# A change to a kernel

A Trainium2 kernel in raw Bass. Each change is traced through the code before it is run; then its result is given, and at the end why.

## The inputs

From the reference program:

~~~python
D_MODEL = 1024
BATCH = 1
SEQ = 128
DEPTH = 1
DEC_BATCH = 1
DEC_SEQ = 1024
PAST_LEN = 128
F32 = jnp.float32
GRID_W = 64
EPS = 1e-6
NEG = -1e30
M_HEADS = 4
M_WIDTH = D_MODEL // 2
M_DH = M_WIDTH // M_HEADS
M_CHUNK = 64
A_HEADS = 8
A_KV = 2
A_REP = A_HEADS // A_KV
A_DH = (D_MODEL // 2) // A_HEADS
WINDOW = 128
BLOCK = 128
ROPE_BASE = 10000.0
IN_SIZES = (M_WIDTH, M_WIDTH, M_WIDTH, M_WIDTH, 4 * M_HEADS, A_HEADS * A_DH, A_KV * A_DH, A_KV * A_DH)
IN_COLS = 4 * M_WIDTH + 4 * M_HEADS + (A_HEADS + 2 * A_KV) * A_DH
N_KEYS = 128
N_EXPERTS = N_KEYS * N_KEYS
P_HEADS = 8
P_DKEY = 256
P_HALF = P_DKEY // 2
P_TOPK = 16
P_TOKBLK = 128
kernel_name = 'hybrid_mlstm_swa_peer_diffusion_step'
_drawn_inputs = setup_inputs
def setup_inputs(seed: int = 0) -> dict:
    key = jax.random.key(seed)
    ks = jax.random.split(key, 28)
    def nrm(k, shape, s=1.0):
        return (s * jax.random.normal(k, shape)).astype(F32)
    gate_base = jnp.tile(jnp.repeat(jnp.array([0.0, 3.0], F32), M_HEADS), 2)
    return {
        'x_prompt': nrm(ks[0], (BATCH, SEQ, D_MODEL)),
        'x_sample': nrm(ks[1], (DEC_BATCH, DEC_SEQ, D_MODEL)),
        'c': nrm(ks[2], (DEC_BATCH, D_MODEL)),
        'cache_attn_k': nrm(ks[3], (DEC_BATCH, DEPTH, PAST_LEN, A_KV, A_DH)),
        'cache_attn_v': nrm(ks[4], (DEC_BATCH, DEPTH, PAST_LEN, A_KV, A_DH)),
        'state_mlstm_C': nrm(ks[5], (DEC_BATCH, DEPTH, 2, M_HEADS, M_DH, M_DH)),
        'state_mlstm_n': nrm(ks[6], (DEC_BATCH, DEPTH, 2, M_HEADS, M_DH)),
        'state_mlstm_m': nrm(ks[7], (DEC_BATCH, DEPTH, 2, M_HEADS)),
        'c_ctx': nrm(ks[8], (D_MODEL,)),
        'w_ada': nrm(ks[9], (DEPTH, D_MODEL, 6 * D_MODEL), D_MODEL ** -0.5),
        'b_ada': nrm(ks[10], (DEPTH, 6 * D_MODEL), 0.01),
        'norm1_g': 1.0 + nrm(ks[11], (DEPTH, D_MODEL), 0.05),
        'norm2_g': 1.0 + nrm(ks[12], (DEPTH, D_MODEL), 0.05),
        'w_in': nrm(ks[13], (DEPTH, D_MODEL, IN_COLS), D_MODEL ** -0.5),
        'b_gates': gate_base + nrm(ks[14], (DEPTH, 4 * M_HEADS), 0.5),
        'mh_norm_g': 1.0 + nrm(ks[15], (DEPTH, M_WIDTH), 0.05),
        'q_norm_g': 1.0 + nrm(ks[16], (DEPTH, A_DH), 0.05),
        'k_norm_g': 1.0 + nrm(ks[17], (DEPTH, A_DH), 0.05),
        'sink_logits': nrm(ks[18], (DEPTH, A_HEADS)),
        'w_out': nrm(ks[19], (DEPTH, D_MODEL, D_MODEL), D_MODEL ** -0.5),
        'peer_w_q': nrm(ks[20], (DEPTH, D_MODEL, P_HEADS * P_DKEY), D_MODEL ** -0.5),
        'peer_sub_a': nrm(ks[21], (DEPTH, N_KEYS, P_HALF), P_HALF ** -0.5),
        'peer_sub_b': nrm(ks[22], (DEPTH, N_KEYS, P_HALF), P_HALF ** -0.5),
        'peer_u': nrm(ks[23], (DEPTH, N_EXPERTS, D_MODEL), D_MODEL ** -0.5),
        'peer_v': nrm(ks[24], (DEPTH, N_EXPERTS, D_MODEL), P_HEADS ** -0.5),
    }
def setup_inputs(seed=0):
    import zlib
    import numpy as np
    out = dict(_drawn_inputs(seed))
    spreads = {}
    factors = {'state_mlstm_C': 5.638,
     'state_mlstm_n': 8.0,
     'state_mlstm_m': 8.0,
     'mh_norm_g': 3.198,
     'q_norm_g': 7.988,
     'sink_logits': 44.354}
    for name, (base, spread) in spreads.items():
        noise = np.random.default_rng([zlib.crc32(name.encode()), seed]).standard_normal(out[name].shape)
        drawn = base * np.exp(spread * noise) if base else spread * noise
        out[name] = __import__('jax').numpy.asarray(drawn.astype(out[name].dtype))
    for name, factor in factors.items():
        out[name] = (out[name] * factor).astype(out[name].dtype)
    return out
~~~

## The kernel

This version passes the check below. Parts that the changes do not touch are left out, as marked.

~~~python
from contextlib import ExitStack
from itertools import chain, repeat
import numpy as np
import concourse.bass as bass
from concourse import mybir
ALU = mybir.AluOpType
ACT = mybir.ActivationFunctionType
AX = mybir.AxisListType
F32 = mybir.dt.float32
U32 = mybir.dt.uint32
P = 128
D = 1024
KD = D // P
TILES = 9
COND = 2
MH, MW = 4, 512
AH, AKV, ADH = 8, 2, 64
QKH = AH + AKV
PH, TOPK = 8, 16
SLOTS = PH * TOPK
GROUP = 8
NSIDE = 2 * PH
# ... lines 23 to 31 left out
class Count:
    def __init__(self, eng, sem, per=0, t=0, tick=None):
        self.eng, self.sem, self.base, self.k, self.tick = eng, sem, t * per, 0, tick
    def link(self, ins):
        self.k += 1
        ins.then_inc(self.sem, 1)
        self.eng.wait_ge(self.sem, self.base + self.k)
        if self.tick is not None:
            self.eng.sem_inc(self.tick, 1)
def conditioning(nc, g, io):
# ... lines 42 to 44 left out
    with ExitStack() as ctx:
        def sb(name, shape, dt=F32):
            return ctx.enter_context(nc.sbuf_tensor(name, shape, dt))
        def sem(name):
            return ctx.enter_context(nc.semaphore(name))
# ... lines 50 to 57 left out
        ss = sb("ada_ss", [P, TILES])
# ... lines 59 to 78 left out
        with nc.Block() as block:
            @block.sync
            def _(sp):
# ... lines 82 to 93 left out
            def _(act):
# ... lines 95 to 97 left out
                act.activation(silu[:], cond[:], ACT.Exp, scale=-1.0).then_inc(s_exp, 1)
                for i in range(TILES):
                    act.wait_ge(s_x[i % 2], 16 * (i // 2 + 1))
                    act.activation(sq[:], xt[:, i % 2, :], ACT.Square, accum_out=ss[:, i:i + 1]).then_inc(s_sq, 1)
# ... lines 102 to 107 left out
            def _(pool):
# ... lines 109 to 125 left out
            def _(pe):
# ... lines 127 to 154 left out
            def _(dve):
# ... lines 156 to 160 left out
                dve.tensor_tensor(silu[:], silu[:], cond[:], ALU.mult).then_inc(s_silu, 1)
                for j in range(RING):
                    dve.sem_inc(s_free[j], 1)
                with dve.Fori(0, NCH // RING) as r:
                    for j in range(RING):
                        dve.wait_ge(s_mm, r * RING + (j + 1))
                        o = r * (RING * CH) + j * CH
                        dve.tensor_tensor(mod[:, bass.ds(o, CH)], acc[j][0:COND, :], mod[:, bass.ds(o, CH)],
                                          ALU.add).then_inc(s_free[j], 1)
                dve.wait_ge(s_sq, TILES)
                dve.tensor_scalar(g.rstd[:], ss[:], 1.0 / D, EPS, ALU.mult, ALU.add).then_inc(s_ms, 1)
# ... lines 172 to 187 left out
def project_in(nc, g, io):
    with ExitStack() as ctx:
        def sb(name, shape, dt=F32):
            return ctx.enter_context(nc.sbuf_tensor(name, shape, dt))
        def sem(name):
            return ctx.enter_context(nc.semaphore(name))
        def psum(name):
            return ctx.enter_context(nc.psum_tensor(name, [P, 512], F32))
# ... lines 196 to 198 left out
        heads = sb("in_heads", [P, QKH * ADH + AKV * ADH + 4 * MH])
# ... lines 200 to 205 left out
        gates = sb("in_gates", [P, P])
# ... lines 207 to 224 left out
        s_mid = sem("in_dve_chain")
# ... lines 226 to 241 left out
        with nc.Block() as block:
            @block.sync
            def _(sp):
# ... lines 245 to 257 left out
            def _(pool):
                pool.memset(gates[:], 0.0).then_inc(s_small, 1)
                def tile(t):
                    pool.wait_ge(s_x, t * 16 + 16)
                    pool.tensor_tensor(xn[:], xn[:], g.rstd[:, bass.ds(t, 1)].to_broadcast([P, D]),
                                       ALU.mult).then_inc(s_xn, 1)
                    pool.wait_ge(s_normed, t + 1)
                    pool.sem_inc(g.s_tick, 1)
                    src = heads[:, 0:QKH * ADH].rearrange("p (h s c) -> p h s c", s=2, c=ADH // 4)
                    dst = turned[:].rearrange("p (h s c) -> p h s c", s=2, c=ADH // 4)
                    pool.tensor_copy(dst[:, :, 0, :], src[:, :, 1, :])
                    pool.tensor_copy(dst[:, :, 1, :], src[:, :, 0, :]).then_inc(s_swap, 1)
# ... lines 270 to 273 left out
            def _(pe):
                pe.wait_ge(g.s_w_in, 16 * KD)
                def tile(t, first=False):
# ... lines 277 to 312 left out
                    pe.transpose(akTp[:, 2 * P:3 * P], gates[:], g.ident[:]).then_inc(s_attT, 1)
# ... lines 314 to 317 left out
            def _(act):
                def tile(t, cnd, first=False):
                    act.wait_ge(s_xT, t + 1)
                    if not first:
                        act.wait_ge(s_z, t * 6)
                    for k in range(4, KD):
                        last = act.activation(hT[:, k, :], xTp[1][:, (k - 4) * P:(k - 3) * P], ACT.Identity,
                                              bias=g.shift[:, 0, k, cnd:cnd + 1], scale=g.scale[:, 0, k, cnd:cnd + 1])
                    last.then_inc(s_hT1, 1)
                    act.wait_ge(s_rt_in, t + 1)
                    act.activation(rms[:], rms[:], ACT.Sqrt).then_inc(s_rt, 1)
                    act.wait_ge(s_z, t * 6 + 3)
                    if not first:
                        act.wait_ge(s_qkT, t * 2)
                        act.wait_ge(s_kv_out, t * 16)
                    act.activation(q[:], zp[2][:], ACT.Copy, scale=float(P) ** -0.5).then_inc(s_za, 1)
                    act.wait_ge(s_z, t * 6 + 4)
                    act.activation(kv[:, 0:MW], zp[0][:], ACT.Copy).then_inc(s_za, 1)
                    act.wait_ge(s_z, t * 6 + 5)
                    act.activation(kv[:, MW:2 * MW], zp[1][:], ACT.Copy).then_inc(s_za, 1)
                    act.wait_ge(s_z, t * 6 + 6)
                    act.activation(g.mo[:, t, :], zp[2][:], ACT.Copy).then_inc(s_za, 1)
                    act.wait_ge(s_za, t * 4 + 3)
                    act.dma_start(g.kv_dram[t], kv[:]).then_inc(s_kv_out, 16)
                    if not first:
                        act.wait_ge(s_qkT_out, t * 16)
                        act.wait_ge(s_aqT_out, t * 16)
                    for i in range(2):
                        act.wait_ge(s_qkT, t * 2 + (i + 1))
                        act.activation(qkT[:, i * MW:(i + 1) * MW], xTp[i][:], ACT.Copy).then_inc(s_qkTe, 1)
                    act.wait_ge(s_qkTe, t * 2 + 2)
                    act.dma_start(g.qkT_dram[t], qkT[:]).then_inc(s_qkT_out, 16)
                    act.wait_ge(s_attT, t + 1)
                    act.activation(aqT[:], aqTp[:], ACT.Copy).then_inc(s_aqTe, 1)
                    act.wait_ge(s_aqTe, t + 1)
                    act.dma_start(g.aqT_dram[t], aqT[:]).then_inc(s_aqT_out, 16)
# ... lines 354 to 360 left out
            def _(dve):
# ... lines 362 to 365 left out
                def tile(t, cnd, first=False):
# ... lines 367 to 379 left out
                    dve.tensor_copy(heads[:, 0:NQ], zp[0][:]).then_inc(s_zd, 1)
                    dve.wait_ge(s_z, t * 6 + 2)
                    dve.tensor_copy(heads[:, NQ:NQ + REST], zp[1][:, 0:REST]).then_inc(s_zd, 1)
# ... lines 383 to 386 left out
                    dve.tensor_scalar(rms[:], rms[:], 1.0 / ADH, EPS, ALU.mult, ALU.add).then_inc(s_rt_in, 1)
# ... lines 388 to 390 left out
                    dve.tensor_tensor(heads[:, 0:NK], heads[:, 0:NK], g10[:], ALU.mult).then_inc(s_normed, 1)
                    dve.wait_ge(s_normed, t + 1)
                    if first:
                        dve.tensor_copy(g.new_kv[:], heads[:, NQ:NQ + 2 * AKV * ADH]).then_inc(g.s_new_kv, 1)
# ... lines 395 to 409 left out
                    dve.tensor_tensor(gv, heads[:, NK + AKV * ADH:].rearrange("p (a r) -> p a r", a=4),
                                      bg[:].rearrange("p (a r) -> p a r", a=4), ALU.add).then_inc(s_att, 1)
# ... lines 412 to 419 left out
def mlstm(nc, g, io):
    ROW = TILES * P
    with ExitStack() as ctx:
        def sb(name, shape, dt=F32):
            return ctx.enter_context(nc.sbuf_tensor(name, shape, dt))
        def sem(name):
            return ctx.enter_context(nc.semaphore(name))
        def psum(name, shape):
            return ctx.enter_context(nc.psum_tensor(name, shape, F32))
# ... lines 429 to 476 left out
        s_mid = sem("ml_dve_chain")
# ... lines 478 to 480 left out
        with nc.Block() as block:
# ... lines 482 to 484 left out
            def _(sp):
# ... lines 486 to 488 left out
                def load(t, first=False):
                    for d in range(2):
                        ti = tiles(t)[d]
                        if not first:
                            sp.wait_ge(s_o, t * 4 - 2 + 2 * d)
                            sp.wait_ge(s_gk, t * 2 - 1 + d)
                            sp.sem_inc(g.s_tick, 1)
# ... lines 496 to 510 left out
            def _(act):
                for d in range(2):
                    act.wait_ge(s_dve, 2 + d)
                    act.activation(cum[d][:], cum[d][:], ACT.Exp, scale=-1.0).then_inc(s_exp, 1)
                    act.wait_ge(s_exp, d + 1)
                    act.activation(cum[d][:], cum[d][:], ACT.Ln, bias=1.0).then_inc(s_ln, 1)
                def step(t, first=False):
                    for d in range(2):
# ... lines 519 to 525 left out
                        act.activation(cols[d][:, 4, :], misc[:, P:P + MH], ACT.Exp).then_inc(s_cols, 1)
# ... lines 527 to 542 left out
            def _(pool):
# ... lines 544 to 548 left out
                def step(t, first=False):
                    for d in range(2):
                        u = t * 2 + d
                        if not first:
                            pool.wait_ge(s_col, u - 1)
                            pool.sem_inc(g.s_tick, 1)
                        pool.tensor_copy(rfix[d][:], rows[d][:, bass.ds(tiles(t)[d] * P, P)]).then_inc(s_r, 1)
                    for d in range(2):
# ... lines 557 to 561 left out
                        pool.tensor_tensor(gk[d][:], kk[d][:], cols[d][:, 3, :].unsqueeze(2).to_broadcast([P, MH, P]),
                                           ALU.mult).then_inc(s_gk, 1)
# ... lines 564 to 567 left out
            def _(pe):
# ... lines 569 to 626 left out
            def _(dve):
# ... lines 628 to 638 left out
                for d in range(2):
# ... lines 640 to 666 left out
                    dve.tensor_tensor(chunks(rows[d][96:96 + MH, :]), chunks(rows[d][0:MH, :]), last_negM,
                                      ALU.add).then_inc(s_rows, 1)
                def step(t, state, first=False):
                    for d in range(2):
# ... lines 671 to 677 left out
                        dve.tensor_tensor(sT[d][:], qkP[:], ew[d][:], ALU.mult).then_inc(s_s, 1)
                        for p in range(2):
                            dve.wait_ge(s_c, u * 2 + (p + 1))
                            dve.wait_ge(s_cols, u + 1)
                            for j in range(2):
                                h = 2 * p + j
                                dve.scalar_tensor_tensor(state[d][:, h, :], state[d][:, h, :], cols[d][:, 4, h:h + 1],
                                                         cP[:, j, 0:C1], ALU.mult, ALU.add).then_inc(s_cn, 1)
# ... lines 686 to 688 left out
                            dve.tensor_tensor(nv, nv, oP[p][:, :, 0:C1], ALU.add).then_inc(s_n, 1)
# ... lines 690 to 693 left out
                        dve.tensor_tensor(g.h_dir[d][:, ti, :].rearrange("p (h n) -> p h n", h=MH), num[d][:, :, 0:P],
                                          den[d][:].unsqueeze(2).to_broadcast([P, MH, P]), ALU.mult).then_inc(s_h, 1)
# ... lines 696 to 698 left out
def attend(nc, g, io):
    with ExitStack() as ctx:
        def sb(name, shape, dt=F32):
            return ctx.enter_context(nc.sbuf_tensor(name, shape, dt))
        def sem(name):
            return ctx.enter_context(nc.semaphore(name))
        def psum(name):
            return ctx.enter_context(nc.psum_tensor(name, [P, 512], F32))
# ... lines 707 to 730 left out
        ss = sb("at_ss", [P, 1])
# ... lines 732 to 780 left out
        def interleave(t, front, tail):
            work = iter(()) if isinstance(t, int) and t == 0 else tail
# ... lines 783 to 792 left out
        with nc.Block() as block:
            @block.sync
            def _(sp):
# ... lines 796 to 816 left out
            def _(pool):
                pool.wait_ge(s_small, 64)
                def tile(t, first=False):
                    c = Count(pool, s_pool, POOLS, t)
                    if not first:
                        pool.wait_ge(s_mixm, t)
                        pool.wait_ge(s_sc, t * AH)
                    pool.tensor_copy(kw[:], g.akT[:, :, bass.ds(t * P, 3 * P)]).then_inc(s_kw, 1)
                    c.link(pool.tensor_tensor(hs[:], g.h_dir[0][:, t, :], g.h_dir[1][:, t, :], ALU.add))
                    pool.tensor_tensor(hq[:], hs[:], hs[:], ALU.mult).then_inc(s_hs, 1)
                    pool.wait_ge(s_hr, t + 1)
                    hv = hs[:].rearrange("p (h n) -> p h n", h=MH)
                    c.link(pool.tensor_tensor(hv, hv, hr[:].unsqueeze(2).to_broadcast([P, MH, P]), ALU.mult))
                    c.link(pool.tensor_tensor(hs[:], hs[:], mhg[:], ALU.mult))
                    if not first:
                        pool.wait_ge(s_mT, t)
                    pool.tensor_tensor(mix[:, 0:MW], hs[:], sg[:], ALU.mult).then_inc(s_mixm, 1)
# ... lines 834 to 837 left out
            def _(pe):
                def front(t, work):
# ... lines 840 to 849 left out
                    def turn(h):
                        pe.wait_ge(s_p, t * AH + (h + 1))
                        if not (first and h < 2):
                            pe.wait_ge(s_pT, t * AH + (h - 1))
                        for j in range(4):
                            mm = pe.transpose(tP[h % 2][:, j * P:(j + 1) * P], p[h % 2][:, j * P:(j + 1) * P], g.ident[:])
                        mm.then_inc(s_pTp, 1)
# ... lines 857 to 869 left out
                    for h in range(AH):
# ... lines 871 to 875 left out
                        if h in (0, 1, 2, 6):
                            next(work, None)
                    values(AH - 1)
                def tail(t, cnd):
                    first = isinstance(t, int) and t == 0
# ... lines 881 to 885 left out
                    for k in range(KD):
# ... lines 887 to 889 left out
                    if first:
                        pe.wait_ge(s_wo, 16 * KD)
                    pe.wait_ge(s_mTa, t + 1)
                    pe.wait_ge(s_mTd, t + 1)
                    for half in range(2):
                        for k in range(KD):
                            mm = pe.matmul(uP[2 - 2 * half][:], mixT[:, k, :], w_out[:, k, half * 512:(half + 1) * 512],
                                           start=(k == 0), stop=(k == KD - 1))
# ... lines 898 to 900 left out
                    for k in range(KD):
# ... lines 902 to 906 left out
                    for k in range(KD):
# ... lines 908 to 912 left out
            def _(act):
                def front(t, work):
                    first = isinstance(t, int) and t == 0
                    if not first:
                        act.wait_ge(s_mixm, t)
                    act.activation(sg[:], g.mo[:, t, :], ACT.Exp, scale=-1.0).then_inc(s_sge, 1)
                    def weigh(h):
# ... lines 920 to 922 left out
                        act.activation(p[h % 2][:], s[h % 2][:], ACT.Exp, bias=nmx[:, h:h + 1],
                                       accum_out=rs[:, h:h + 1]).then_inc(s_p, 1)
                    weigh(0)
                    for h in range(AH):
# ... lines 927 to 932 left out
                        if h in (0, 4, 5):
                            next(work, None)
# ... lines 935 to 938 left out
                    act.activation(es[:], es[:], ACT.Exp).then_inc(s_es, 1)
                def tail(t, cnd):
                    first = isinstance(t, int) and t == 0
# ... lines 942 to 947 left out
                    act.activation(xn[:], x1[:], ACT.Square, accum_out=ss[:]).then_inc(s_sq, 1)
                    yield
                    act.wait_ge(s_ms, t + 1)
                    act.activation(ss[:], ss[:], ACT.Sqrt).then_inc(s_rt, 1)
                    yield
                    act.wait_ge(s_xT, t + 1)
                    for k in range(4, KD):
                        last = act.activation(h2T[:, k, :], uP[2][:, (k - 4) * P:(k - 3) * P], ACT.Identity,
                                              bias=g.shift[:, 1, k, cnd:cnd + 1], scale=g.scale[:, 1, k, cnd:cnd + 1])
# ... lines 957 to 968 left out
            def _(dve):
                def front(t, work):
                    first = isinstance(t, int) and t == 0
                    c = Count(dve, s_front, FRONT, t)
                    dve.wait_ge(s_hs, t + 1)
                    c.link(dve.tensor_reduce(hr[:], hq[:].rearrange("p (h n) -> p h n", h=MH), AX.X, ALU.add))
                    dve.tensor_scalar(hr[:], hr[:], 1.0 / P, EPS, ALU.mult, ALU.add).then_inc(s_hm, 1)
                    dve.wait_ge(s_q, t * 32 + 32)
                    for h in range(AH):
# ... lines 978 to 980 left out
                        dve.sem_inc(g.s_tick, 1)
                        dve.tensor_tensor_reduce(out=s[h % 2][:], in0=sP[h % 2][:], in1=mask[:], scale=float(ADH) ** -0.5,
                                                 scalar=sink[:, h:h + 1], op0=ALU.add, op1=ALU.max,
                                                 accum_out=mxs[:, h:h + 1]).then_inc(s_s, 1)
                        dve.wait_ge(s_s, t * AH + (h + 1))
                        dve.tensor_scalar(nmx[:, h:h + 1], mxs[:, h:h + 1], -1.0, None, ALU.mult).then_inc(s_nm, 1)
                        if h == 1:
                            dve.wait_ge(s_sge, t + 1)
                            c.link(dve.tensor_scalar(sg[:], sg[:], 1.0, None, ALU.add))
                            c.link(dve.reciprocal(sg[:], sg[:]))
                        if h in (0, 3, 5, 6):
                            next(work, None)
# ... lines 993 to 995 left out
                    dve.tensor_tensor(es[:], sink[:], nmx[:], ALU.add).then_inc(s_dif, 1)
                    dve.wait_ge(s_hrt, t + 1)
                    dve.reciprocal(hr[:], hr[:]).then_inc(s_hr, 1)
                    next(work, None)
                    dve.wait_ge(s_es, t + 1)
                    dve.wait_ge(s_p, t * AH + AH)
                    c.link(dve.tensor_tensor(es[:], es[:], rs[:], ALU.add))
                    c.link(dve.reciprocal(es[:], es[:]))
# ... lines 1004 to 1006 left out
                    dve.tensor_tensor(mix[:, MW:D].rearrange("p (h n) -> p h n", h=AH),
                                      aP[:].rearrange("p (h n) -> p h n", h=AH),
                                      es[:].unsqueeze(2).to_broadcast([P, AH, ADH]), ALU.mult).then_inc(s_mixa, 1)
                def tail(t, cnd):
                    first = isinstance(t, int) and t == 0
                    c = Count(dve, s_tail, TAIL, t)
# ... lines 1013 to 1018 left out
                    for half in range(2):
                        hc = slice(half * 512, (half + 1) * 512)
                        dve.wait_ge(s_wo_mm, t * 2 + (half + 1))
                        c.link(dve.tensor_tensor(x1[:, hc], uP[2 - 2 * half][:], g.gate1[:, cnd, hc], ALU.mult))
                        dve.tensor_tensor(x1[:, hc], x1[:, hc], x[:, hc], ALU.add).then_inc(s_x1, 1)
                    yield
                    dve.wait_ge(s_sq, t + 1)
                    dve.tensor_scalar(ss[:], ss[:], 1.0 / D, EPS, ALU.mult, ALU.add).then_inc(s_ms, 1)
                    yield
                    dve.wait_ge(s_rt, t + 1)
                    c.link(dve.reciprocal(ss[:], ss[:]))
                    dve.tensor_scalar(xn[:], x1[:], ss[:], None, ALU.mult).then_inc(s_xn, 1)
# ... lines 1031 to 1034 left out
                    for k in range(4):
                        last = dve.tensor_scalar(h2T[:, k, :], uP[1][:, k * P:(k + 1) * P], g.scale[:, 1, k, cnd:cnd + 1],
                                                 g.shift[:, 1, k, cnd:cnd + 1], ALU.mult, ALU.add)
# ... lines 1038 to 1043 left out
def peer(nc, g, io):
    PAIR = 2 * GROUP
    TURNS = SLOTS // PAIR
    NG = NSIDE // 4
    LINKS = NG * 4 + 1 + 2 * 4 + 13
    BATCH = 2
    NB = PAIR // BATCH
    LOW = -3.0e38
    with ExitStack() as ctx:
        def sb(name, shape, dt=F32):
            return ctx.enter_context(nc.sbuf_tensor(name, shape, dt))
        def sem(name):
            return ctx.enter_context(nc.semaphore(name))
        w_q = sb("pe_w_q", [P, KD, 2 * D])
        subT = sb("pe_subT", [P, 2, P])
        h2T = sb("pe_h2T", [P, KD, P])
# ... lines 1060 to 1062 left out
        val = sb("pe_val", [P, NSIDE, TOPK])
        idx = sb("pe_idx", [P, NSIDE, TOPK], U32)
        idf = sb("pe_idf", [P, NSIDE, TOPK])
        cand = sb("pe_cand", [P, PH, TOPK * TOPK])
        crest = rest[:].rearrange("p (h s) k -> p h (s k)", s=2)
        top = sb("pe_top", [P, PH, TOPK])
        pos = sb("pe_pos", [P, PH, TOPK], U32)
        psel = sb("pe_pos_part", [P, 2, SLOTS], U32)
        pself = sb("pe_pos_partf", [P, 2, SLOTS])
        iota = sb("pe_iota", [P, TOPK])
        ab = sb("pe_ab", [P, 2, SLOTS])
        gsum = sb("pe_gsum", [P, PH])
        gex = sb("pe_gexp", [P, PH, TOPK])
# ... lines 1076 to 1082 left out
        dot = sb("pe_dot", [P, PAIR])
        gelu = sb("pe_gelu", [P, PAIR])
        w = sb("pe_w", [P, PAIR])
        diag = sb("pe_diag", [P, GROUP, P])
        zero = sb("pe_zero", [P, 512])
# ... lines 1088 to 1094 stand in the diff
        s_c = sem("pe_scores_done")
# ... lines 1096 to 1101 stand in the diff
        s_g = [sem(f"pe_fetched{i}") for i in range(GROUP)]
        s_idx = sem("pe_fetch_idx_ready")
        s_h = sem("pe_h2_in")
        s_x = sem("pe_x1_in")
        s_dot = sem("pe_dot_ready")
# ... lines 1107 to 1112 left out
        s_out = sem("pe_out_ready")
        s_st = sem("pe_stored")
        with nc.Block() as block:
            @block.sync
            def _(sp):
# ... lines 1118 to 1125 stand in the diff
                    sp.wait_ge(s_dot, t * SLOTS + SLOTS)
                    sp.dma_start(h2[:], g.h2_dram[t + 1]).then_inc(s_h, 16)
                    sp.wait_ge(s_out, t + 1)
                    sp.dma_start(io.y[t], x1[:]).then_inc(s_st, 16)
                    sp.wait_ge(s_st, t * 16 + 16)
                    sp.dma_start(x1[:], g.x1_dram[t + 1]).then_inc(s_x, 16)
                sp.wait_ge(s_q, NG)
                sp.dma_start(flat, g.h2T_dram[1]).then_inc(s_hT, 16)
                with sp.Fori(0, TILES - 2) as t:
                    sp.wait_ge(s_q, t * NG + 2 * NG)
# ... lines 1136 to 1142 left out
            def _(pool):
                pool.iota(iota[:], pattern=[[1, TOPK]], base=0, channel_multiplier=0,
                          allow_small_or_imprecise_dtypes=True).then_inc(s_const, 1)
                pool.memset(zero[:], 0.0).then_inc(s_const, 1)
                def turn(t, r, first=False):
                    n = t * TURNS + r
                    for half in range(2):
                        if not first:
                            pool.wait_ge(s_dot, n * PAIR - PAIR + GROUP * (half + 1))
                            pool.sem_inc(g.s_tick, 1)
                        pool.tensor_copy(idg[half][:], g.eidx[:, t, bass.ds(r * PAIR + half * GROUP, GROUP)]).then_inc(s_idx, 1)
                        pool.wait_ge(s_idx, n * 2 + (half + 1))
                        for j in range(GROUP):
                            i = half * GROUP + j
                            if not (first and half == 0):
                                pool.wait_ge(s_pv, n * PAIR + (i - GROUP + 1))
                            pool.sem_inc(g.s_tick, 1)
                            pool.indirect_dma_start(out=ring[j][:], out_offset=None, in_=io.uv,
                                                    in_offset=bass.IndirectOffsetOnAxis(ap=idg[half][:, j:j + 1], axis=0),
# ... lines 1162 to 1171 stand in the diff
            @block.tensor
            def _(pe):
                def query(t, b, j, first=False):
                    if j == 0 and not (first and b < 2):
                        pe.wait_ge(s_qT, t * NG + (b - 1))
# ... lines 1177 to 1179 left out
                    for k in range(KD):
                        mm = pe.matmul(qP[b % 2][:, j, :], w_q[:, k, i * P:(i + 1) * P], h2T[:, k, :],
                                       start=(k == 0), stop=(k == KD - 1))
                    if j == 3:
                        mm.then_inc(s_q, 1)
                def scores(t, b, first=False):
                    pe.wait_ge(s_qT, t * NG + (b + 1))
                    if not (first and b < 2):
                        pe.wait_ge(s_sc, t * NG + (b - 1))
# ... lines 1189 to 1191 left out
                def turn(t, r, retrieve=False):
                    n = t * TURNS + r
                    for i in range(PAIR):
                        pe.wait_ge(s_diag, n * PAIR + (i + 1))
                        for b in range(2):
                            mm = pe.matmul(acc[b][:], diag[:, i % GROUP, :], ring[i % GROUP][:, D + b * 512:D + (b + 1) * 512],
                                           start=False, stop=False)
                        mm.then_inc(s_pv, 1)
                        m = r * NB + i // BATCH if retrieve else 0
                        if retrieve and i % BATCH == 1:
                            if m < NSIDE:
                                query(t + 1, m // 4, m % 4)
                            if m >= 7 and (m - 7) % 4 == 0 and (m - 7) // 4 < NG:
                                scores(t + 1, (m - 7) // 4)
                def tile(t, first=False, more=True):
                    if not first:
                        pe.wait_ge(s_gated, t * 2)
                    for b in range(2):
                        pe.matmul(acc[b][:], zero[:, 0:P], zero[:], start=True, stop=False)
                    if more:
                        for r in range(3):
                            turn(t, r, True)
                    with pe.Fori(3 if more else 0, TURNS) as r:
                        turn(t, r)
                    for b in range(2):
                        mm = pe.matmul(acc[b][:], zero[:, 0:P], zero[:], start=False, stop=True)
# ... lines 1218 to 1225 stand in the diff
                        scores(0, b - 1, True)
                scores(0, NG - 1, True)
                tile(0, True)
                with pe.Fori(1, TILES - 1) as t:
                    tile(t)
                tile(TILES - 1, more=False)
            @block.scalar
            def _(act):
                def turned(t, b, first=False):
                    act.wait_ge(s_q, t * NG + (b + 1))
                    if not (first and b < 2):
                        act.wait_ge(s_c, t * NG + (b - 1))
                    act.activation(qT[b % 2][:], qP[b % 2][:], ACT.Copy).then_inc(s_qT, 1)
                def out(t, b, first=False):
                    act.wait_ge(s_c, t * NG + (b + 1))
# ... lines 1241 to 1249 stand in the diff
                        sl = slice(q * BATCH, (q + 1) * BATCH)
                        act.wait_ge(s_dot, n * PAIR + BATCH * (q + 1))
                        act.activation(gelu[:, sl], dot[:, sl], ACT.Gelu_apprx_tanh).then_inc(s_gelu, 1)
                        act.wait_ge(s_w, n * NB + (q + 1))
                        for i in range(q * BATCH, (q + 1) * BATCH):
                            if not (first and i < GROUP):
                                act.wait_ge(s_pv, n * PAIR + (i - GROUP + 1))
                            act.activation(diag[:, i % GROUP, :], g.ident[:], ACT.Copy, scale=w[:, i:i + 1]).then_inc(s_diag, 1)
                        m = r * NB + q if retrieve else 0
                        if retrieve:
                            if m >= 6 and (m - 6) % 4 == 0 and (m - 6) // 4 < NG:
# ... lines 1261 to 1274 stand in the diff
                            turn(t, r)
                for b in range(NG):
                    turned(0, b, True)
# ... lines 1278 to 1284 stand in the diff
                tile(TILES - 1, more=False)
            @block.vector
            def _(dve):
                def top16(c, rows, src, left, v, ix, last_sem=None):
# ... lines 1289 to 1303 left out
                    for r in rows[2:]:
                        ins = dve.max_index(ix[:, r, 0:8], v[:, r, 0:8], src[:, r, :])
                        if last_sem is not None and r == end:
                            ins.then_inc(last_sem, 1)
                    for r in rows[:-1]:
# ... lines 1309 to 1355 stand in the diff
                    for q in range(NB):
                        sl = slice(q * BATCH, (q + 1) * BATCH)
                        for i in range(q * BATCH, (q + 1) * BATCH):
                            j = i % GROUP
                            dve.wait_ge(s_g[j], n * 32 + 16 * (i // GROUP + 1))
                            dve.tensor_tensor_reduce(out=ring[j][:, 0:D], in0=ring[j][:, 0:D], in1=h2[:],
                                                     scale=1.0, scalar=0.0, op0=ALU.mult, op1=ALU.add,
                                                     accum_out=dot[:, i:i + 1]).then_inc(s_dot, 1)
                        next(work, None)
# ... lines 1365 to 1379 stand in the diff
                    dve.wait_ge(s_acc, t + 1)
                    dve.wait_ge(s_x, t * 16 + 16)
                    for b in range(2):
                        hc = slice(b * 512, (b + 1) * 512)
                        dve.tensor_tensor(gated[:, hc], acc[b][:], g.gate2[:, cnd, hc], ALU.mult).then_inc(s_gated, 1)
# ... lines 1385 to 1394 stand in the diff
def program(nc, tensors):
    ctx = ExitStack()
    io = Names()
    io.x = tensors["x"]
    io.cond_cols = tensors["cond_cols"]
    io.w_ada = tensors["w_ada"]
    io.b_ada = tensors["b_ada"]
    io.norm_cols = tensors["norm_cols"]
    io.w_in = tensors["w_in"]
    io.b_gates = tensors["b_gates"]
    io.head_norm = tensors["head_norm"]
    io.trig = tensors["trig"]
    io.m0 = tensors["m0"]
    io.c0 = tensors["c0"]
    io.cache_kT = tensors["cache_kT"]
    io.cache_v = tensors["cache_v"]
    io.att_mask = tensors["att_mask"]
    io.sink = tensors["sink"]
    io.mh_g = tensors["mh_g"]
    io.w_out = tensors["w_out"]
    io.w_q = tensors["w_q"]
    io.subT = tensors["subT"]
    io.uv = tensors["uv"]
    io.y = tensors["y"]
    io.new_kv = tensors["new_kv"]
    io.new_c = tensors["new_c"]
    io.new_m = tensors["new_m"]
    with ctx:
        def sb(name, shape, dt=F32):
            return ctx.enter_context(nc.sbuf_tensor(name, shape, dt))
# ... lines 1425 to 1430 left out
        g.shift = sb("shift", [P, 2, KD, COND])
        g.scale = sb("scale", [P, 2, KD, COND])
        g.gate2 = sb("gate2", [P, COND, D])
        g.new_kv = sb("new_kv", [P, 2 * AKV * ADH])
        g.eidx = sb("eidx", [P, TILES, SLOTS], U32)
        g.gates = sb("gates", [P, TILES, SLOTS])
        g.s_w_in = ctx.enter_context(nc.semaphore("w_in_in"))
        g.s_tick = ctx.enter_context(nc.semaphore("tick"))
# ... lines 1439 to 1445 left out
        with ExitStack() as mixers:
            def msb(name, shape, dt=F32):
                return mixers.enter_context(nc.sbuf_tensor(name, shape, dt))
# ... lines 1449 to 1451 left out
            with ExitStack() as weights:
                g.w_in = weights.enter_context(nc.sbuf_tensor("w_in", [P, KD, IN_COLS], F32, side="right"))
# ... lines 1454 to 1463 left out
def layout(inputs):
# ... lines 1465 to 1467 left out
    def cols(a):
        return a.reshape(a.shape[0], KD, P).transpose(2, 0, 1)
# ... lines 1470 to 1475 left out
    for pos in (tok // GRID_W, tok % GRID_W):
        ang = pos.astype(np.float32)[:, None] * inv[None, :]
# ... lines 1478 to 1495 left out
    return {
        "x": np.concatenate([A["x_prompt"][0], A["x_sample"][0]]).reshape(TILES, P, D),
        "cond_cols": np.stack([A["c_ctx"], A["c"][0]]).reshape(COND, KD, P).transpose(2, 1, 0),
# ... lines 1499 to 1513 left out
        "w_q": A["peer_w_q"][0],
# ... lines 1515 to 1542 left out
~~~

## The check

Each version is built for the chip and then run in the instruction-level simulator with its race detector on. The run must end, and the outputs must be finite and agree with the reference within bounds. A version can fail by a data race, a semaphore race, a deadlock, NaN or inf, wrong values, a read of memory that it has not written, or a refusal by the build. The simulator fills memory that was never written with NaN and refuses most reads of bytes that still belong to an earlier tile.

## Change 1, to the kernel above

~~~diff
--- before.py
+++ after.py
@@ -1088,7 +1088,7 @@
         acc = [ctx.enter_context(nc.psum_tensor(f"pe_acc{i}", [P, 512], F32)) for i in range(2)]
         s_small = sem("pe_small_in")
         s_const = sem("pe_const_ready")
-        s_wq = sem("pe_w_q_in")
+        s_wq = [sem(f"pe_w_q_in{b}") for b in range(NG)]
         s_hT = sem("pe_h2T_in")
         s_q = sem("pe_q_done")
         s_qT = sem("pe_qT_ready")
@@ -1096,6 +1096,7 @@
         s_sc = sem("pe_scores_ready")
         s_top = sem("pe_sides_done")
         s_mid = sem("pe_dve_chain")
+        s_mid0 = sem("pe_dve_chain_tile0")
         s_gd = sem("pe_gate_diff")
         s_ge = sem("pe_gate_exp")
         s_route = sem("pe_route_done")
@@ -1118,8 +1119,9 @@
                 flat = h2T[:].rearrange("p k n -> p (k n)")
                 sp.dma_start(subT[:], io.subT).then_inc(s_small, 16)
                 sp.dma_start(flat, g.h2T_dram[0]).then_inc(s_hT, 16)
-                for k in range(KD):
-                    sp.dma_start(w_q[:, k, :], io.w_q[k * P:(k + 1) * P, :]).then_inc(s_wq, 16)
+                for b in range(NG):
+                    cb = slice(b * 4 * P, (b + 1) * 4 * P)
+                    sp.dma_start(w_q[:, :, cb], io.w_q[:, cb].rearrange("(k p) n -> p k n", p=P)).then_inc(s_wq[b], 16)
                 sp.dma_start(h2[:], g.h2_dram[0]).then_inc(s_h, 16)
                 sp.dma_start(x1[:], g.x1_dram[0]).then_inc(s_x, 16)
                 def after(t, more=True):
@@ -1162,10 +1164,13 @@
                                                     ).then_inc(s_g[j], 16)
                 pool.wait_ge(s_route, 1)
                 turn(0, 0, True)
-                with pool.Fori(1, TURNS) as r:
+                with pool.Fori(1, TURNS // 2) as r:
+                    turn(0, r)
+                pool.wait_ge(s_route, 2)
+                with pool.Fori(TURNS // 2, TURNS) as r:
                     turn(0, r)
                 with pool.Fori(1, TILES) as t:
-                    pool.wait_ge(s_route, t + 1)
+                    pool.wait_ge(s_route, t + 2)
                     pool.sem_inc(g.s_tick, 1)
                     with pool.Fori(0, TURNS) as r:
                         turn(t, r)
@@ -1218,8 +1223,8 @@
                     mm.then_inc(s_acc, 1)
                 pe.wait_ge(s_const, 2)
                 pe.wait_ge(s_small, 16)
-                pe.wait_ge(s_wq, 16 * KD)
                 for b in range(NG):
+                    pe.wait_ge(s_wq[b], 16)
                     for j in range(4):
                         query(0, b, j, True)
                     if b >= 1:
@@ -1241,9 +1246,9 @@
                     if not first:
                         act.wait_ge(s_top, t * NG + (b + 1 - NG))
                     act.activation(sc[:, 4 * b:4 * b + 4, :], cP[b % 2][:], ACT.Copy).then_inc(s_sc, 1)
-                def gate_exp(t):
-                    act.wait_ge(s_gd, t + 1)
-                    act.activation(gex[:], gex[:], ACT.Exp).then_inc(s_ge, 1)
+                def gate_exp(n, heads=slice(0, PH)):
+                    act.wait_ge(s_gd, n)
+                    act.activation(gex[:, heads, :], gex[:, heads, :], ACT.Exp).then_inc(s_ge, 1)
                 def turn(t, r, first=False, retrieve=False):
                     n = t * TURNS + r
                     for q in range(NB):
@@ -1261,14 +1266,17 @@
                                 turned(t + 1, (m - 6) // 4)
                             if m >= 10 and (m - 10) % 4 == 0 and (m - 10) // 4 < NG:
                                 out(t + 1, (m - 10) // 4)
+                            if isinstance(t, int) and t == 0 and m == 15:
+                                gate_exp(2, slice(PH // 2, PH))
                 def tile(t, first=False, more=True):
                     if first or more:
                         for r in range(3):
                             turn(t, r, first and r == 0, more)
-                        with act.Fori(3, 5) as r:
+                        late = 7 if first else 5
+                        with act.Fori(3, late) as r:
                             turn(t, r)
-                        gate_exp(t + 1)
-                        with act.Fori(5, TURNS) as r:
+                        gate_exp(t + 3)
+                        with act.Fori(late, TURNS) as r:
                             turn(t, r)
                     else:
                         with act.Fori(0, TURNS) as r:
@@ -1278,7 +1286,7 @@
                     if b >= 1:
                         out(0, b - 1, True)
                 out(0, NG - 1, True)
-                gate_exp(0)
+                gate_exp(1, slice(0, PH // 2))
                 tile(0, True)
                 with act.Fori(1, TILES - 1) as t:
                     tile(t)
@@ -1309,47 +1317,49 @@
                         dve.max_index(ix[:, r, 8:16], v[:, r, 8:16], left[:, r, :])
                     c.link(dve.max_index(ix[:, end, 8:16], v[:, end, 8:16], left[:, end, :]))
                     yield
-                def retrieval(c, t):
-                    for b in range(NG):
+                def retrieval(c, t, n, h0=0, h1=PH):
+                    H = h1 - h0
+                    hh, ss = slice(h0, h1), slice(h0 * TOPK, h1 * TOPK)
+                    for b in range(h0 // 2, h1 // 2):
                         dve.wait_ge(s_sc, t * NG + (b + 1))
                         dve.sem_inc(g.s_tick, 1)
                         yield from top16(c, range(4 * b, 4 * b + 4), sc, rest, val, idx, s_top)
-                    v4 = val[:].rearrange("p (h s) k -> p h s k", s=2)
-                    c4 = cand[:].rearrange("p h (a b) -> p h a b", a=TOPK)
-                    c.link(dve.tensor_tensor(c4, v4[:, :, 0, :].unsqueeze(3).to_broadcast([P, PH, TOPK, TOPK]),
-                                             v4[:, :, 1, :].unsqueeze(2).to_broadcast([P, PH, TOPK, TOPK]), ALU.add))
+                    v4 = val[:].rearrange("p (h s) k -> p h s k", s=2)[:, hh]
+                    c4 = cand[:].rearrange("p h (a b) -> p h a b", a=TOPK)[:, hh]
+                    c.link(dve.tensor_tensor(c4, v4[:, :, 0, :].unsqueeze(3).to_broadcast([P, H, TOPK, TOPK]),
+                                             v4[:, :, 1, :].unsqueeze(2).to_broadcast([P, H, TOPK, TOPK]), ALU.add))
                     yield
-                    for b in range(2):
+                    for b in range(h0 // 4, h1 // 4):
                         yield from top16(c, range(4 * b, 4 * b + 4), cand, crest, top, pos)
-                    dve.tensor_tensor(gex[:], top[:], top[:, :, 0:1].to_broadcast([P, PH, TOPK]),
+                    dve.tensor_tensor(gex[:, hh, :], top[:, hh, :], top[:, hh, 0:1].to_broadcast([P, H, TOPK]),
                                       ALU.subtract).then_inc(s_gd, 1)
-                    posf = pos[:].rearrange("p h k -> p (h k)")
-                    c.link(dve.tensor_scalar(psel[:, 0, :], posf, 4, None, ALU.logical_shift_right))
-                    c.link(dve.tensor_scalar(psel[:, 1, :], posf, TOPK - 1, None, ALU.bitwise_and))
-                    c.link(dve.tensor_copy(pself[:], psel[:]))
-                    c.link(dve.tensor_copy(idf[:], idx[:]))
+                    posf = pos[:].rearrange("p h k -> p (h k)")[:, ss]
+                    c.link(dve.tensor_scalar(psel[:, 0, ss], posf, 4, None, ALU.logical_shift_right))
+                    c.link(dve.tensor_scalar(psel[:, 1, ss], posf, TOPK - 1, None, ALU.bitwise_and))
+                    c.link(dve.tensor_copy(pself[:, :, ss], psel[:, :, ss]))
+                    c.link(dve.tensor_copy(idf[:, 2 * h0:2 * h1, :], idx[:, 2 * h0:2 * h1, :]))
                     yield
-                    i4 = idf[:].rearrange("p (h s) k -> p h s k", s=2)
+                    i4 = idf[:].rearrange("p (h s) k -> p h s k", s=2)[:, hh]
                     for side, hit in enumerate((cand[:], crest)):
-                        h3 = hit.rearrange("p h (a b) -> p (h a) b", a=TOPK)
-                        h4 = hit.rearrange("p h (a b) -> p h a b", a=TOPK)
-                        c.link(dve.tensor_tensor(h3, pself[:, side, :].unsqueeze(2).to_broadcast([P, SLOTS, TOPK]),
-                                                 iota[:].unsqueeze(1).to_broadcast([P, SLOTS, TOPK]), ALU.is_equal))
+                        h3 = hit[:, hh].rearrange("p h (a b) -> p (h a) b", a=TOPK)
+                        h4 = hit[:, hh].rearrange("p h (a b) -> p h a b", a=TOPK)
+                        c.link(dve.tensor_tensor(h3, pself[:, side, ss].unsqueeze(2).to_broadcast([P, H * TOPK, TOPK]),
+                                                 iota[:].unsqueeze(1).to_broadcast([P, H * TOPK, TOPK]), ALU.is_equal))
                         yield
-                        c.link(dve.tensor_tensor(h4, h4, i4[:, :, side, :].unsqueeze(2).to_broadcast([P, PH, TOPK, TOPK]),
+                        c.link(dve.tensor_tensor(h4, h4, i4[:, :, side, :].unsqueeze(2).to_broadcast([P, H, TOPK, TOPK]),
                                                  ALU.mult))
                         yield
-                        c.link(dve.tensor_reduce(ab[:, side, :], h3, AX.X, ALU.add))
+                        c.link(dve.tensor_reduce(ab[:, side, ss], h3, AX.X, ALU.add))
                         yield
-                    c.link(dve.scalar_tensor_tensor(g.eidx[:, t, :], ab[:, 0, :], float(P), ab[:, 1, :], ALU.mult, ALU.add))
-                    dve.wait_ge(s_ge, t + 1)
-                    c.link(dve.tensor_reduce(gsum[:], gex[:], AX.X, ALU.add))
-                    c.link(dve.reciprocal(gsum[:], gsum[:]))
-                    dve.tensor_tensor(g.gates[:, t, :].rearrange("p (h k) -> p h k", h=PH), gex[:],
-                                      gsum[:].unsqueeze(2).to_broadcast([P, PH, TOPK]), ALU.mult).then_inc(s_route, 1)
-                    dve.wait_ge(s_route, t + 1)
+                    c.link(dve.scalar_tensor_tensor(g.eidx[:, t, ss], ab[:, 0, ss], float(P), ab[:, 1, ss], ALU.mult, ALU.add))
+                    dve.wait_ge(s_ge, n)
+                    c.link(dve.tensor_reduce(gsum[:, hh], gex[:, hh, :], AX.X, ALU.add))
+                    c.link(dve.reciprocal(gsum[:, hh], gsum[:, hh]))
+                    dve.tensor_tensor(g.gates[:, t, ss].rearrange("p (h k) -> p h k", h=H), gex[:, hh, :],
+                                      gsum[:, hh].unsqueeze(2).to_broadcast([P, H, TOPK]), ALU.mult).then_inc(s_route, 1)
+                    dve.wait_ge(s_route, n)
                     dve.sem_inc(g.s_tick, 1)
-                    assert c.k == LINKS, c.k
+                    assert H < PH or c.k == LINKS, c.k
                 idle = iter(())
                 def turn(t, r, work):
                     n = t * TURNS + r
@@ -1365,15 +1375,19 @@
                         dve.wait_ge(s_gelu, n * NB + (q + 1))
                         dve.tensor_tensor(w[:, sl], gelu[:, sl], g.gates[:, t, bass.ds(r * PAIR + q * BATCH, BATCH)],
                                           ALU.mult).then_inc(s_w, 1)
-                def tile(t, cnd, more=True):
+                def tile(t, cnd, more=True, rest_of_0=None):
                     dve.wait_ge(s_h, t * 16 + 16)
                     dve.sem_inc(g.s_tick, 1)
                     if more:
-                        work = retrieval(Count(dve, s_mid, LINKS, t + 1, g.s_tick), t + 1)
-                        turn(t, 0, idle)
-                        turn(t, 1, chain(repeat(None, 4), work))
-                        for r in range(2, TURNS):
+                        work = retrieval(Count(dve, s_mid, LINKS, t, g.s_tick), t + 1, t + 3)
+                        if rest_of_0 is not None:
+                            work = chain(rest_of_0, work)
+                        else:
+                            work = chain(repeat(None, NB + 4), work)
+                        for r in range(TURNS):
                             turn(t, r, work)
+                        for _ in work:
+                            pass
                     else:
                         with dve.Fori(0, TURNS) as r:
                             turn(t, r, idle)
@@ -1385,10 +1399,10 @@
                     dve.wait_ge(s_gated, t * 2 + 2)
                     dve.tensor_tensor(x1[:], x1[:], gated[:], ALU.add).then_inc(s_out, 1)
                 dve.wait_ge(s_const, 2)
-                c = Count(dve, s_mid, LINKS, 0, g.s_tick)
-                for _ in retrieval(c, 0):
+                c = Count(dve, s_mid0, tick=g.s_tick)
+                for _ in retrieval(c, 0, 1, 0, PH // 2):
                     pass
-                tile(0, 0)
+                tile(0, 0, rest_of_0=retrieval(c, 0, 2, PH // 2, PH))
                 with dve.Fori(1, TILES - 1) as t:
                     tile(t, 1)
                 tile(TILES - 1, 1, more=False)
~~~

### Trace

1. The diff, hunk by hunk.
 - `s_wq` becomes a list of NG = 4 semaphores; `s_mid0` is new.
 - SP loads `w_q` as four column blocks of 512 instead of eight row blocks.
 - Pool splits tile 0's turns at TURNS // 2 = 4, and later tiles wait `s_route` at t + 2.
 - PE waits `s_wq[b]` before each block's queries.
 - Act's `gate_exp` takes a count and heads. A call is added at m == 15 of tile 0, and the loop boundary `late` is 7 for the first tile, 5 otherwise.
 - Act's opening call covers heads 0 to 3.
 - DVE's `retrieval` takes `n, h0, h1` and slices `val`, `cand`, `gex`, `psel`, `pself`, `idf`, `ab`, `gsum`, `g.eidx`, `g.gates`.
 - DVE's `tile` chains `rest_of_0` with tile 1's retrieval, or 12 Nones with the retrieval, and drains the rest.
 - DVE's opening does heads 0 to 3 only, on `s_mid0`.

2. Weights. Is every column that a query reads covered by its wait? Block b writes `w_q[:, :, 512b:512b+512]` for all k. `query(0, b, j, True)` reads column block i; its definition is left out, but the four blocks of 128 per b that fill `qP[b % 2]` match i = 4b + j. Each semaphore has one DMA of 16 and a wait of 16. The Trainium skill's DMA page says that only the full 16 shows that the data landed, and one semaphore per transfer meets that. The source `(k p) n -> p k n` reorders on the DRAM side, and the SBUF side keeps partitions in dim 0. This closes.

3. Pool. PAIR = 16 and TURNS = 128 / 16 = 8. Heads 0 to 3 own slots 0..63, which are turns 0 to 3. The loop `pool.Fori(1, TURNS // 2)` runs turns 1, 2, 3 under `s_route` 1. Turn 4 begins at slot 64, after `s_route` 2. Tile 1 waits 3, tile 8 waits 10, and the increments total 2 + 8 = 10. No index is fetched before the linked `g.eidx` write.

4. Scratch shared by the halves. `val` and `idx` rows 8..15, `rest` rows 8..15 (which are `crest` heads 4..7), and `cand`, `top`, `pos` heads 4..7 are disjoint from the first half. Can Act's `out(1, 0)` overwrite `sc` rows that the second half still needs? It writes rows 0..3 after `s_top` 1. Rows 8..11 wait for `s_top` 3, which the second half produces, and `out(1, 2)` comes only at m = 18. Covered.

5. Counts of DVE links. The two halves share one `Count` on `s_mid0`, so k continues. The full retrieval of tile t + 1 uses base t * LINKS on `s_mid`: 0 for tile 1, LINKS for tile 2. The assert still applies when H = 8. Consistent.

6. Lockstep of DVE and Act. Number the q steps of a tile 1..64, eight per turn. At step s DVE does its dot products, `next(work, None)`, then `dve.wait_ge(s_gelu, n * NB + (q + 1))` and the `s_w` increment. At step s Act does gelu, `act.wait_ge(s_w, ...)` and the diagonals, so an Act `gate_exp` placed after step S requires DVE to have completed step S. DVE can reach only the `next` of step S + 1 before it needs Act again. Two conditions follow: the `s_gd` increment must sit in a `next` at or before S + 1, and DVE's `wait_ge(s_ge, n)` must sit in a `next` at or after S + 1.

7. Part of `top16` is left out, so its yields need a bound. Let x be the yields of the four side calls plus the two candidate calls. Around them the printed code yields once after `cand`, once after `idf`, and 3 × 2 = 6 times in the side loop. So `s_gd` comes in next number x + 2, and the `s_ge` wait in next number x + 9. In the passing kernel, work starts after turn 0 and 4 Nones, at step 13, which puts these at steps x + 14 and x + 21. Its `gate_exp(t + 1)` stands after turns 0..4, so S = 40. The conditions give x + 14 ≤ 41 and x + 21 ≥ 41, hence 20 ≤ x ≤ 27. All calls take four rows; four yields per call gives x = 24, which agrees.

8. The same test on steady tiles after the change: `repeat(None, NB + 4)` spends 12 steps, so retrieval again starts at step 13, and S stays 40. With x = 24, `s_gd` is at step 38 and the wait at step 45. It holds.

9. Second half of tile 0: two side calls and one candidate call give x / 2 = 12 yields. `s_gd` 2 comes in next 14 and the `s_ge` 2 wait in next 12 + 1 + 1 + 6 + 1 = 21. Act's added call follows m == 15, so S = 16. 14 ≤ 17 and 21 ≥ 17, so this exchange completes. Route 2 is finished at step 21, in turn 2, ahead of turn 4's gates.

10. Tile 1's retrieval, chained inside tile 0. `rest_of_0` yields x / 2 + 8 = 20 times; its exhausting `next` is number 21, and `chain` runs the first piece of the new generator in that same call. Piece k therefore runs at step 20 + k. `s_gd` 3 is at step 46. `dve.wait_ge(s_ge, 3)` is in piece 33, at step 53, which is turn 6, q = 4.

11. Where does Act produce `s_ge` 3? In `tile(0, True)`, `late = 7`, `act.Fori(3, late)` runs turns 3, 4, 5, 6, and `gate_exp(t + 3)` = `gate_exp(3)` follows step 56. Act at step 53 issues gelu and waits `s_w` ≥ 53. DVE at step 53 has issued its dot products and sits inside `next(work)` on `s_ge` ≥ 3 with `s_ge` at 2, before its `s_w` increment. Act cannot pass step 53, and DVE cannot either. Both wait for ever.

12. Could the hidden yield count avoid this? The wait is at step x / 2 + 8 + x + 9 = 1.5x + 17, and it must be at least 57, so x ≥ 26.7. The passing kernel allows at most 27, and x = 4·(side yields) + 2·(candidate yields) is even, so at most 26. That puts the wait at step 56, still before Act's call. No allowed count escapes.

13. Other places: `gex` halves are disjoint, and tile 1's `gex` write comes after route 2's waited read. SBUF gains nothing. No earlier fault appears in the printed lines. The forecast is a certain cycle in tile 0 between DVE's wait for `s_ge` 3 and Act's wait for `s_w`, independent of timing.

Verdict before the run: it deadlocks (chance of passing: 4 in 100).

### Result

The version deadlocked.

~~~text
DeadlockException: Deadlock detected!
simulate(): machine quiescent with 14 timeline(s) still parked — deadlock:
  Core 0: DVE waits for ACT, ACT waits for DVE.
  The program has branches, so an instruction said to be still to come may never run.
  Core 0: DVE is stuck at I-6677 (TensorReduce, kernel.py:1356): pe_gate_exp (Sem232) is 2 and must be >= 3. ACT I-5038 (Activation, kernel.py:1251) would add 1, but comes 24 instructions after I-4991, where ACT is stuck; 1 more instruction would add to it.
  Core 0: ACT is stuck at I-4991 (RegisterAlu, just before kernel.py:1262): pe_w_ready (Sem247) is 52 and must be >= 53. DVE I-6687 (TensorTensor, kernel.py:1376) would add 1, but comes 6 instructions after I-6677, where DVE is stuck; 83 more instructions would add to it.
  Core 0: PE is stuck at I-4039 (Matmult, kernel.py:1202): pe_diag_ready (Sem248) is 104 and must be >= 105. ACT I-4935 (Activation, kernel.py:1262) adds 1 on each pass of its loop, and ACT is stuck in that loop at I-4991; 127 more instructions would add to it.
  Core 0: SP is stuck at I-8323 (FusedRegOps, just before kernel.py:1129): pe_dot_ready (Sem245) is 106 and must be >= 128. DVE I-8612 (ISA, kernel.py:1371) would add 1, but comes 8 instructions after I-6677, where DVE is stuck; 165 more instructions would a
~~~

## Trying a fix

Step 11 found it: DVE parks on `pe_gate_exp` 2 of 3, ACT on `pe_w_ready` 52 of 53. By steps 6 and 10, the call `gate_exp(3)` must follow a step from 45 to 52. Only turn boundary 48 qualifies, so `late` must be 6.

~~~diff
--- before.py
+++ after.py
@@ -1273,5 +1273,5 @@
                         for r in range(3):
                             turn(t, r, first and r == 0, more)
-                        late = 7 if first else 5
+                        late = 6 if first else 5
                         with act.Fori(3, late) as r:
                             turn(t, r)
~~~

With `late` 6, Act waits for `s_gd` 3 after step 48. DVE supplies it at step 46 and needs `s_ge` 3 only at step 53, so both waits are met. Steady tiles keep 38, 40 and 45. No semaphore count or buffer changes. The yields of `top16` are inferred, but the stall at 53 matches them. What remains is a race or a wrong value later on that the deadlock hid, which the printed lines do not suggest. Chance of passing: 93 in 100.

The patched version passed the check.

The run confirms that the patched version completes in the simulator; it was not run on a chip. The patch cures the fault and keeps the split retrieval, the early routing and the weight blocks. It adds no wait and gives up nothing of the change. "`late` must be 6" holds for a call on a turn boundary with DVE's pieces unmoved; a call inside turn 5 or 6, after a step from 45 to 52, would also meet both bounds. The count of 24 yields rests partly on left-out lines, and the stall at step 53 supports it.

## Why change 1 failed

The deciding rule comes from the order of waits inside one step of `turn` on each engine: with Act's gate exponent after step S, DVE's `s_gd` increment must fall at or before step S + 1, and its `s_ge` wait at or after it. Before the change one start of the work and one boundary served every tile that retrieved: the increment came at step 38, the exponent after step 40 and the wait at step 45. The change put tile 1's increment at step 46 and its wait at step 53 of tile 0, but its exponent after step 56.

A chip would be harmed too: the Trainium skill's page on debugging hangs lists an unsatisfiable set of semaphore waits as a cause of a hang.

The trace in hindsight. The forecast of a deadlock was right. Steps 10 and 11 decided it and hold. Steps 7 to 10 rest on the left-out yields of `top16`, taken as four per call, and the result bears the resulting position out. Step 12 bounds the hidden count through the earlier kernel, so the guess was not needed for the verdict, though choosing the new boundary did need the position. Step 2's column order in `query` also rests on left-out lines; the patched version, which leaves it alone, passed. The trace named no second fault, and none showed.

To carry over. When work is redistributed across interleaved generator steps, number the step of each cross-engine increment and wait, and check every call placed at a fixed turn against them, the first tile apart from the steady ones.
